# A change to a kernel

A Trainium2 kernel in Tile. Each change is traced through the code before it is run; then its result is given, and at the end why.

## The inputs

From the reference program:

~~~python
D_MODEL = 2048
BATCH = 1
SEQ = 512
DEPTH = 1
HEAD_DIM = 128
D_ATTN = D_MODEL // 2
N_ATTN_HEADS = D_ATTN // HEAD_DIM
D_GMLP = D_MODEL - D_ATTN
N_GMLP_HEADS = D_GMLP // HEAD_DIM
D_MIX = D_ATTN + D_GMLP
CHUNK = 128
Q_BLOCK = 128
D_FF = 4 * D_MODEL
D_IN_PROJ = 3 * D_ATTN + N_ATTN_HEADS + 2 * D_GMLP
EPS = 1e-6
kernel_name = "hymba_fox_gmlp_hybrid_block"
_first_inputs = setup_inputs
_narrow_inputs = setup_inputs
~~~

The reference program's inputs, by name, type and shape:

~~~text
x: float32 [1, 512, 2048]
norm_mix_g: float32 [1, 2048]
w_in: float32 [1, 2048, 5128]
b_f: float32 [1, 8]
gmlp_ln_g: float32 [1, 1024]
gmlp_ln_b: float32 [1, 1024]
w_s: float32 [1, 8, 128, 128]
b_s: float32 [1, 8, 128]
attn_out_g: float32 [1, 1024]
gmlp_out_g: float32 [1, 1024]
w_out: float32 [1, 2048, 2048]
norm_ffn_g: float32 [1, 2048]
w_ff1: float32 [1, 2048, 8192]
w_ff2: float32 [1, 8192, 2048]
norm_final_g: float32 [2048]
~~~

## The kernel

This version passes the check below. Parts that the changes do not touch are left out, as marked.

~~~python
import math
from contextlib import ExitStack
import concourse.bass as bass
from concourse import mybir
from concourse.masks import make_identity
from concourse._compat import with_exitstack
F32 = mybir.dt.float32
F32R = mybir.dt.float32r
BF16 = mybir.dt.bfloat16
AF = mybir.ActivationFunctionType
ALU = mybir.AluOpType
AX = mybir.AxisListType
PE = mybir.EngineType.PE
P = 128
D = 2048
S = 512
NT = S // P
KT = D // P
DA = 1024
H = 8
DFF = 8192
NU = DFF // 512
# ... lines 23 to 26 left out
G_MIX, G_OUT, G_FFN, B_S, B_F, G_LAST = 0, 16, 32, 48, 56, 57
AHEAD = 3
@with_exitstack
def hybrid_block(ctx, tc, xT, win, wf_in, wout, w1, w2, cols_in, ln_in, ws_in, out):
    nc = tc.nc
    const = ctx.enter_context(tc.tile_pool(name="const", bufs=1))
# ... lines 33 to 52 stand in the diff
        return ps_mm.tile([P, 512], F32, tag="mm", name=name)
    def ax(name, which=0):
        return ps_ax.tile([P, 512], F32, tag=f"ax{which}", name=name)
    def f(ap):
        return ap.bitcast(F32)
    warm = t2("warm").bitcast(BF16)[:, 0:512]
    nc.vector.memset(warm, 0.0)
    nc.scalar.copy(sm.tile([P, 1], F32, tag="rs", name="act_warm"), warm[:, 0:1])
# ... lines 61 to 67 left out
    nc.gpsimd.memset(one_col, 1.0)
    mask = const.tile([P, P], F32, name="mask")
    nc.gpsimd.memset(mask, 0.0)
    nc.gpsimd.affine_select(out=mask, in_=mask, pattern=[[-1, P]], compare_op=ALU.is_ge,
                            fill=MASKED, base=0, channel_multiplier=1)
    cols = const.tile([P, 73], F32, name="cols")
# ... lines 74 to 81 stand in the diff
    def load_x(k, n, eng=None):
        (eng or nc.sync).dma_start(out=xr[k // 4][:, k % 4:k % 4 + n, :], in_=xT[k:k + n].rearrange("k p c -> p k c"))
    def split_x(k):
        t = xr[k // 4][:, k % 4, :]
        nc.scalar.copy(xh[k], t)
        nc.vector.tensor_tensor(xl[k], t, f(xh[k]), ALU.subtract)
    def square_x(k):
        t = xr[k // 4][:, k % 4, :]
        if k == 0:
            nc.scalar.activation(ss1, t, AF.Square)
        else:
            nc.scalar.activation(t, t, AF.Square)
            nc.gpsimd.tensor_tensor(ss1, ss1, t, ALU.add)
# ... lines 95 to 102 stand in the diff
        inv_root(r, pr[:, 0:NT], n, NT)
    def spread_parts(r, name):
        dg, dh, dl = t2(f"dg_{name}"), t2(f"dh_{name}", F32R), t2(f"dl_{name}", F32R)
        for tb in range(NT):
            nc.vector.tensor_scalar(dg[:, tb * P:(tb + 1) * P], ident, r[:, tb:tb + 1], None, ALU.mult)
        nc.scalar.copy(dh, dg)
        nc.vector.tensor_tensor(dl, dg, f(dh), ALU.subtract)
        return dh, dl
    def spread(dst, dh, dl, name):
        pb = ax(f"pb_{name}", 1)
# ... lines 113 to 115 left out
    def mm3(ps, ah, al, bh, bl, start, stop):
        nc.tensor.matmul(ps, lhsT=ah, rhs=bh, start=start, stop=False)
        nc.tensor.matmul(ps, lhsT=ah, rhs=bl, start=False, stop=False)
        nc.tensor.matmul(ps, lhsT=al, rhs=bh, start=False, stop=stop)
    def split_w(raw, gcol, name, pool, tags):
        wh = pool.tile([P, 512], F32R, tag=tags[0], name=f"wh_{name}")
        wl = pool.tile([P, 512], F32R, tag=tags[1], name=f"wl_{name}")
        if gcol is None:
            nc.scalar.copy(wh, raw)
            nc.vector.tensor_tensor(wl, raw, f(wh), ALU.subtract)
        else:
            g = cols[:, gcol:gcol + 1]
            nc.scalar.activation(wh, raw, AF.Copy, scale=g)
            nc.vector.scalar_tensor_tensor(wl, raw, g, f(wh), ALU.mult, ALU.subtract)
        return wh, wl
    def load_pair(src, name, parts=1):
        raw = raw_pool.tile([P, 2, 512], F32, tag="raw", name=f"raw_{name}")
        flat = raw.rearrange("p a b -> p (a b)")
# ... lines 134 to 138 left out
    def unit(name, src, piece, nk, gcol, act, feature_major, done, pre=None, split=None, post=None):
        units.append(dict(name=name, src=src, piece=piece, nk=nk, gcol=gcol, act=act,
                          feature_major=feature_major, done=done, pre=pre, split=split,
                          post=post))
    tasks = []
    def start_task(gen, wait=1):
        tasks.append([wait, gen])
    def tick():
        for t in list(tasks):
            t[0] -= 1
            if t[0] <= 0:
                try:
                    t[0] = next(t[1])
                except StopIteration:
                    tasks.remove(t)
    def run_units():
        steps = [(u, k) for u in units for k in range(u["nk"])]
        ready, raws = {}, {}
        def prepare(i):
            u, k = steps[i]
            if u["pre"]:
                u["pre"](k)
            if k % 2 == 0:
                raws[0] = load_pair(u["src"][u["piece"] + k // 2], f"{u['name']}_{k}", 2 if u["pre"] and i == 0 else 1)
            if u["split"]:
                u["split"](k)
            ready[i] = split_w(raws[0][:, k % 2, :], None if u["gcol"] is None else u["gcol"] + k,
                               f"{u['name']}_{k}", w_pool, ("wh", "wl"))
            if u["post"]:
                u["post"](k)
        n = 0
        for i, (u, k) in enumerate(steps):
# ... lines 171 to 175 left out
            wh, wl = ready.pop(i)
            ah, al = u["act"](k)
            for m in range(4):
                c = slice(m * P, (m + 1) * P)
                first, last = k == 0, k == u["nk"] - 1
# ... lines 181 to 188 left out
    def xact(k):
# ... lines 190 to 198 left out
    def v_done(half):
        def done(ps):
            vh, vl = s8(f"vh{half}", F32R), s8(f"vl{half}", F32R)
            for tb in range(NT):
                r = r1[:, tb:tb + 1]
                nc.scalar.activation(vh[:, tb, :], ps[tb], AF.Copy, scale=r)
                nc.vector.scalar_tensor_tensor(vl[:, tb, :], ps[tb], r, f(vh[:, tb, :]), ALU.mult, ALU.subtract)
            v_half[half] = (vh, vl)
            if half == 0:
                gates()
# ... lines 209 to 266 left out
    attn_h, attn_l = [None] * 2, [None] * 2
    def qk_done(u):
        def done(ps):
            qkh, qkl = s8(f"qkh{u}", F32R), s8(f"qkl{u}", F32R)
            for m in range(4):
                t = t2(f"qkt{u}_{m}")
                nc.vector.scalar_tensor_tensor(t, ps[m], 1.0 / math.sqrt(128.0) if m < 2 else 1.0, rB,
                                               ALU.mult, ALU.mult)
                nc.scalar.copy(qkh[:, m, :], t)
                nc.vector.tensor_tensor(qkl[:, m, :], t, f(qkh[:, m, :]), ALU.subtract)
            qk[u] = (qkh, qkl)
            heads.append(2 * u)
            heads.append(2 * u + 1)
# ... lines 280 to 288 left out
    def head_task(h):
# ... lines 290 to 302 left out
        def scores(qb):
            n = (qb + 1) * P
            q = slice(qb * P, n)
            pS = ax(f"pS{h}_{qb}")
            mm3(pS[:, 0:n], qkh[:, i, q], qkl[:, i, q], qkh[:, 2 + i, 0:n], qkl[:, 2 + i, 0:n], True, True)
            p[qb] = t2(f"p{h}_{qb}")
            mx = sm.tile([P, 2], F32, tag="mx", name=f"mx{h}_{qb}")
            m = mx[:, 0:1]
            if qb:
                nc.vector.tensor_tensor_reduce(p[qb][:, 0:qb * P], pS[:, 0:qb * P], nFk[:, 0:qb * P], 1.0, -3.0e38,
                                               ALU.add, ALU.max, accum_out=m)
            nc.vector.tensor_tensor_reduce(p[qb][:, q], pS[:, q], nFm[:, q], 1.0, m if qb else -3.0e38,
                                           ALU.add, ALU.max, accum_out=mx[:, 1:2])
            nFc = nFq[:, qb, h:h + 1]
            nc.vector.tensor_scalar(m, mx[:, 1:2], nFc, None, ALU.subtract)
            nc.vector.tensor_scalar(m, m, -1.0, nFc, ALU.mult, ALU.subtract)
            rs = sm.tile([P, 1], F32, tag="rs", name=f"rs{h}_{qb}")
            nc.scalar.activation(p[qb][:, 0:n], p[qb][:, 0:n], AF.Exp, bias=m, accum_out=rs)
            nc.vector.reciprocal(rs, rs)
            nc.vector.tensor_scalar(p[qb][:, 0:n], p[qb][:, 0:n], rs, None, ALU.mult)
        def transposes(qb):
            q = slice(qb * P, (qb + 1) * P)
            pT = ax(f"pT{h}_{qb}", 1)
            for kb in range(qb + 1):
                nc.tensor.transpose(pT[:, kb * P:(kb + 1) * P], p[qb][:, kb * P:(kb + 1) * P], ident)
            pTv = pT.rearrange("p (k c) -> p k c", c=P)[:, 0:qb + 1, :]
            nc.scalar.copy(pth[:, 0:qb + 1, q], pTv)
            nc.vector.tensor_tensor(ptl[:, 0:qb + 1, q], pTv, f(pth[:, 0:qb + 1, q]), ALU.subtract)
        scores(0)
        yield 1
        scores(1)
# ... lines 334 to 340 stand in the diff
        transposes(1)
        yield 1
        transposes(2)
        yield 1
        transposes(3)
        yield 3
        vh, vl = v_half[h // 4]
        pO = ax(f"pO{h}", 1)
        for kb in range(NT):
            c = slice(kb * P, S)
            mm3(pO[:, c], vh[:, kb, hc], vl[:, kb, hc], pth[:, kb, c], ptl[:, kb, c], kb == 0, kb == NT - 1)
        if h % 4 == 0:
            attnT[h // 4] = s8(f"attnT{h // 4}")
        a = attnT[h // 4][:, h % 4, :]
        nc.scalar.copy(a, pO)
        if h == 0:
            attnT["ss"] = const.tile([P, 512], F32, tag="ssum", name="ssa")
            nc.gpsimd.tensor_tensor(attnT["ss"], a, a, ALU.mult)
        else:
            sq = t2(f"sqa{h}")
            nc.gpsimd.tensor_tensor(sq, a, a, ALU.mult)
            nc.gpsimd.tensor_tensor(attnT["ss"], attnT["ss"], sq, ALU.add)
        if h == H - 1:
            yield 3
            r = sm.tile([P, NT], F32, tag="rt", name="rt_attn")
            sum_inv_root(r, attnT["ss"], DA, "attn")
            parts = spread_parts(r, "attn")
            yield 5
            spread(rA, *parts, "attn")
    def attn_split_task():
        for c in range(2):
            attn_h[c], attn_l[c] = s8(f"ah{c}", F32R), s8(f"al{c}", F32R)
            for j in range(4):
                nc.scalar.copy(attn_h[c][:, j, :], attnT[c][:, j, :])
                nc.vector.tensor_tensor(attn_l[c][:, j, :], attnT[c][:, j, :], f(attn_h[c][:, j, :]), ALU.subtract)
                yield 1
    def gelu_take(ps, dst):
        for tb in range(NT):
            nc.scalar.activation(dst[:, tb, :], ps[tb], AF.Copy, scale=r1[:, tb:tb + 1])
    def gelu_twice(z, name):
        w = t2(f"w{name}")
        nc.scalar.activation(w, z, AF.Square)
        nc.vector.scalar_tensor_tensor(w, w, 1.0 / GELU_B, z, ALU.add, ALU.mult)
        nc.scalar.activation(w, w, AF.Tanh, scale=GELU_C * GELU_B)
        nc.vector.scalar_tensor_tensor(z, w, 1.0, z, ALU.add, ALU.mult)
# ... lines 386 to 390 left out
    def spatial_weight(h):
        ws = sm.tile([P, P], F32, tag="sel", name=f"ws{h}", bufs=2)
        wsh = sm.tile([P, P], F32R, tag="wsh", name=f"wsh{h}", bufs=2)
        wsl = sm.tile([P, P], F32R, tag="wsl", name=f"wsl{h}", bufs=2)
# ... lines 395 to 397 left out
        nc.scalar.copy(wsh, ws)
        nc.vector.tensor_tensor(wsl, ws, f(wsh), ALU.subtract)
        gate_w[h] = wsh, wsl
    def zv_done(c):
        def done(ps):
            gv[c] = s8(f"gv{c}")
            gelu_take(ps, gv[c])
            start_task(zv_task(c))
        return done
    def zv_task(c):
        if c == 0:
            gate_w["ln"] = s8("ln")
            nc.scalar.dma_start(out=gate_w["ln"], in_=ln_in.broadcast_to([P, 4, 512]))
        for tb in range(NT):
            gelu_twice(gv[c][:, tb, :], f"zv{c}_{tb}")
            nc.vector.bn_stats(bn[:, tb, c, :], gv[c][:, tb, :])
            yield 1
# ... lines 415 to 420 left out
        yield 1
        for cc in range(2):
            gvh[cc], gvl[cc] = s8(f"gvh{cc}", F32R), s8(f"gvl{cc}", F32R)
            for tb in range(NT):
                g = gv[cc][:, tb, :]
                nc.vector.scalar_tensor_tensor(g, g, mv[:, tb, 0:1], ln[:, cc, :], ALU.subtract, ALU.mult)
                nc.vector.scalar_tensor_tensor(g, g, rstd[:, tb:tb + 1], ln[:, 2 + cc, :], ALU.mult, ALU.add)
                nc.scalar.copy(gvh[cc][:, tb, :], g)
                nc.vector.tensor_tensor(gvl[cc][:, tb, :], g, f(gvh[cc][:, tb, :]), ALU.subtract)
                yield 1
    ssg = const.tile([P, NT, 2], F32, name="ssg")
    rg = const.tile([P, NT], F32, name="rg")
    rG = const.tile([P, 512], F32, tag="rB", name="rG")
    gm_h, gm_l = [None] * 2, [None] * 2
    def zu_done(c):
        def done(ps):
            u = s8(f"u{c}")
            gelu_take(ps, u)
            start_task(mix_task(c, u))
        return done
    def mix_task(c, u):
        def mix(j):
            h = 4 * c + j
            hc = slice(j * P, (j + 1) * P)
            pm = ax(f"pm{h}").rearrange("p (t c) -> p t c", c=P)
            wsh, wsl = gate_w[h]
            mm3(pm, wsh, wsl, gvh[c][:, :, hc], gvl[c][:, :, hc], True, True)
            nc.vector.scalar_tensor_tensor(u[:, :, hc], pm, cols[:, B_S + h:B_S + h + 1], u[:, :, hc],
                                           ALU.add, ALU.mult)
        def turn(j):
            if j == 0:
                gm_h[c], gm_l[c] = s8(f"gh{c}", F32R), s8(f"gl{c}", F32R)
            pg = ax(f"pg{c}_{j}", 1 - j % 2)
            for tb in range(NT):
                nc.tensor.transpose(pg[:, tb * P:(tb + 1) * P], u[:, tb, j * P:(j + 1) * P], ident)
            nc.scalar.copy(gm_h[c][:, j, :], pg)
            nc.vector.tensor_tensor(gm_l[c][:, j, :], pg, f(gm_h[c][:, j, :]), ALU.subtract)
        for tb in range(NT):
            gelu_twice(u[:, tb, :], f"zu{c}_{tb}")
            spatial_weight(4 * c + tb) if tb < 2 else None
            yield 1
        yield 2
        mix(0)
        spatial_weight(4 * c + 2)
        yield 1
        mix(1)
        spatial_weight(4 * c + 3)
        yield 2
        mix(2)
        yield 1
# ... lines 471 to 474 left out
        yield 2
        turn(1)
        yield 1
        turn(2)
        for tb in range(NT):
            nc.scalar.activation(t2(f"sqg{c}_{tb}"), u[:, tb, :], AF.Square, accum_out=ssg[:, tb, c:c + 1])
        if c == 1:
            nc.vector.tensor_reduce(rg, ssg, axis=AX.X, op=ALU.add)
            inv_root(rg, rg, DA, NT, 4.0 * EPS)
            parts = spread_parts(rg, "gm")
        yield 1
        turn(3)
        if c == 1:
            yield 4
            spread(rG, *parts, "gm")
    oa = {}
    ffn = {}
    part = {}
# ... lines 493 to 499 stand in the diff
                nc.vector.tensor_tensor(o, ps[m], rA, ALU.mult)
                nc.gpsimd.tensor_tensor(o, o, f(xh[k]), ALU.add)
                nc.gpsimd.tensor_tensor(o, o, f(xl[k]), ALU.add)
# ... lines 503 to 518 stand in the diff
                else:
# ... lines 520 to 525 stand in the diff
    r2 = const.tile([P, NT], F32, name="r2")
    x2d = [dram.tile([P, NT, 512], F32, name=f"x2d{c}") for c in range(4)]
# ... lines 528 to 534 stand in the diff
            nc.sync.dma_start(out=x2d[c][:, :, m * P:(m + 1) * P], in_=xt.rearrange("p (t c) -> p t c", c=P))
# ... lines 536 to 651 stand in the diff
        def prepare(i):
# ... lines 653 to 671 stand in the diff
        def add_ps(c, op=ALU.add):
            def how(t, ps):
# ... lines 674 to 697 stand in the diff
            a = acc[th, q]
            for t in range(2):
                tb = 2 * th + t
                nc.vector.scalar_tensor_tensor(a[:, t, :], a[:, t, :], r2[:, tb:tb + 1], x2l[:, t, :],
                                               ALU.mult, ALU.add)
                nc.scalar.activation(x2l[:, t, :], a[:, t, :], AF.Square, accum_out=sums[:, tb, q:q + 1])
        def finish(th):
            tbs = slice(2 * th, 2 * th + 2)
            r = rl[:, tbs]
            nc.vector.tensor_reduce(r, sums[:, tbs, :], axis=AX.X, op=ALU.add)
            inv_root(r, r, D, 2)
            for q in range(4):
                for t in range(2):
                    a, rt = acc[th, q][:, t, :], rl[:, 2 * th + t:2 * th + t + 1]
                    if t:
                        nc.scalar.activation(a, a, AF.Copy, scale=rt)
                    else:
# ... lines 715 to 721 stand in the diff
                        for t in range(2):
                            c = 2 * jj + j
                            nc.tensor.transpose(ps[:, j * 256 + t * P:j * 256 + (t + 1) * P],
                                                acc[th, q][:, t, c * P:(c + 1) * P], ident)
                    for j in range(2):
                        k = 4 * q + 2 * jj + j
                        g = cols[:, G_LAST + k:G_LAST + k + 1]
                        d = y[:, 2 * jj + j, :]
                        if j:
                            nc.vector.tensor_scalar(d, ps[:, 256:512], g, None, ALU.mult)
                        else:
                            nc.scalar.activation(d, ps[:, 0:256], AF.Copy, scale=g)
                nc.sync.dma_start(out=out[q * 512:(q + 1) * 512, th * 256:(th + 1) * 256].rearrange("(m p) c -> p m c", p=P),
                                  in_=y)
                if q == 1:
                    yield 1
        banks, kept = {}, {}
        def evacuate(x, p):
            kc, n = units2[x]
            first, end = kc == 0, kc == LAST
            o = order_of(x)
            name = f"{x}_{p}"
            lo, hi = 2 * n, 2 * n + 1
            X, Y, Z = banks["X"], banks.get("Y"), banks.get("Z")
            def done(c):
                if end:
                    settle(*c, x2_for[c])
            if p == P1:
                kept[1], how = keep(f"k1_{x}")
                take(X, how)
                if end:
                    for c in ((0, lo), (0, hi), (1, hi), (1, lo)):
                        x2_for[c] = load_x2(*c)
            elif p == P2:
                add_kept((0, lo), kept[1], first, Y, ALU.add, ALU.add)
                done((0, lo))
            elif p == P6:
                kept[2], how = keep(f"k2_{x}")
                take(X, how)
            elif p == P5:
                kept[5], how = keep(f"k5_{x}")
                take(Z, how)
            elif p == P7:
                add_kept((1, hi), kept[5], first, X, ALU.subtract, ALU.add)
                if o is final:
                    take(X, add_ps((1, lo)))
                done((1, hi))
            elif p == P3:
                add_kept((0, hi), kept[2], first, Z, ALU.add, ALU.subtract)
                done((0, hi))
                if o is final:
                    start_task(finish(0), 1)
            elif p == P4:
                b = banks["W"] if o is final else X
                if first:
                    take(b, lambda t, ps: nc.scalar.copy(acc[1, lo][:, t, :], ps))
                else:
                    take(b, add_ps((1, lo)))
# ... lines 780 to 791 stand in the diff
        n_ready = 3
        for i, (x, p, h) in enumerate(groups):
            while n_ready < len(groups) and n_ready <= i + 2:
# ... lines 795 to 804 stand in the diff
                chain, new = "W", True
            if h == 0 and new:
                banks[chain] = [mm(f"b{chain}{x}_{t}") for t in range(2)]
            wh, wl = ready.pop(i)
            a = facs[kc, p]
            for j in range(2):
                for t in range(2):
                    c = slice(j * 256 + t * P, j * 256 + (t + 1) * P)
                    ah, al = a[:, h, c], a[:, h, 512 + j * 256 + t * P:512 + j * 256 + (t + 1) * P]
                    bh, bl = wh[:, j * 512:(j + 1) * 512], wl[:, j * 512:(j + 1) * 512]
                    start, stop = new and h == 0 and j == 0, h == 1 and j == 1
                    for w, (l, r) in enumerate(((ah, bh), (ah, bl), (al, bh))):
                        nc.tensor.matmul(banks[chain][t], lhsT=l, rhs=r, start=start and w == 0,
                                         stop=stop and w == 2, skip_group_check=True)
            if h == 1:
                evacuate(x, p)
                if n == 1:
                    load_factor(kc + 1, p)
            tick()
        while tasks:
            tick()
    def first_load(k):
# ... lines 827 to 829 left out
        elif k % 2 == 0:
            load_x(k, 2)
    def first_post(k):
# ... lines 833 to 837 left out
        if k == KT - 1:
            start_task(norm1_task(), AHEAD)
    def in_unit(i, name, feature_major, done, *hooks):
        unit(name, win, 8 * i, KT, G_MIX, xact, feature_major, done, *hooks)
# ... lines 842 to 848 left out
    in_unit(7, "zv1", False, zv_done(1))
    in_unit(8, "zu0", False, zu_done(0))
    in_unit(9, "zu1", False, zu_done(1))
    def a_unit(c):
        unit(f"oa{c}", wout, 8 * c, 8, G_OUT,
             lambda k: (attn_h[k // 4][:, k % 4, :], attn_l[k // 4][:, k % 4, :]), True, a_done(c))
# ... lines 855 to 876 stand in the diff
    return w.reshape(k // 256, 2, P, c // 512, 512).transpose(3, 0, 2, 1, 4).reshape(-1, P, 1024)
def kernel(**inputs):
    import numpy as _np
    import concourse.bacc as _bacc
    import concourse.tile as _tile
    from concourse import mybir as _mybir
# ... lines 883 to 893 left out
    forget = _np.zeros((1, P), a["b_f"].dtype)
    forget[0, 0:H] = forget[0, 32:32 + H] = a["b_f"][0]
    laid = {
        "xT": a["x"][0].T.reshape(KT, P, S),
        "win": _pieces(_np, _np.concatenate(order, axis=1)),
        "wf": w_in[:, 3 * DA:z0].reshape(KT, P, H).transpose(1, 0, 2),
        "wout": _pieces(_np, a["w_out"][0]),
        "w1": _pieces(_np, a["w_ff1"][0]),
        "w2": a["w_ff2"][0].reshape(NU, 2, 2, P, 4, 512).transpose(0, 4, 1, 3, 2, 5).reshape(-1, P, 1024),
        "cols": _np.concatenate([_np.concatenate(columns).reshape(56, P), forget, a["norm_final_g"].reshape(KT, P)]).T,
# ... lines 904 to 917 left out
~~~

## The check

Each version is built for the chip and then run in the instruction-level simulator with its race detector on. The run must end, and the outputs must be finite and agree with the reference within bounds. A version can fail by a data race, a semaphore race, a deadlock, NaN or inf, wrong values, a read of memory that it has not written, or a refusal by the build. The simulator fills memory that was never written with NaN and refuses most reads of bytes that still belong to an earlier tile. Tile gives a tile its slot at its first write; tiles of one tag take their slots in the order in which the code first writes them, while other ready work may be reordered; a deadlock over slots is found when the kernel is built. The race detector takes semaphore waits and drains, with what follows from them, as order. Queue order serves between TensorE's matmuls and transposes, except in the row-tile case below; on another engine it does not order a compute instruction's write after an earlier compute instruction's read, whatever the distance. It also counts as data races, when nothing orders them, two engines on one PSUM bank and 32-partition quadrant, reads included; two matmuls from different row tiles of one tiling mode into one bank and quadrant; and two Pool instructions in which different Q7 cores both read or both write the same 16 partitions, the cores being counted from each operand's start partition. A wait on an engine's compute instruction covers its earlier compute instructions. Most reads of SBUF or PSUM bytes last written under another tensor's name are refused, padding included.

## Change 1, to the kernel above

~~~diff
--- before.py
+++ after.py
@@ -33,20 +33,20 @@
     sm = ctx.enter_context(tc.tile_pool(name="sm", bufs=4))
     raw_pool = ctx.enter_context(tc.tile_pool(name="raw_pool", bufs=4))
     dram = ctx.enter_context(tc.tile_pool(name="dram", bufs=1, space=bass.MemoryType.DRAM))
-    early = ExitStack()
-    def early_pool(name, bufs):
-        return early.enter_context(tc.tile_pool(name=name, bufs=bufs, side="right", reuse_waits="tile"))
-    b_pool = ctx.enter_context(tc.tile_pool(name="b_pool", bufs=1))
-    xs_stack = ExitStack()
-    w_pool = xs_stack.enter_context(tc.tile_pool(name="w_pool", bufs=4, reuse_waits="tile"))
-    xs_pool = xs_stack.enter_context(tc.tile_pool(name="xs_pool", bufs=32, reuse_waits="tile"))
-    s8_pool = early_pool("s8_pool", 10)
-    t2_pool = early_pool("t2_pool", 7)
+    left_stack, right_stack = ExitStack(), ExitStack()
+    def pool(name, bufs, side, stack=ctx):
+        return stack.enter_context(tc.tile_pool(name=name, bufs=bufs, side=side, reuse_waits="tile"))
+    w_pool = pool("w_pool", 4, "left")
+    sl_pool = pool("sl_pool", 8, "left", left_stack)
+    sx_pool = pool("sx_pool", 2, "right")
+    b_pool = pool("b_pool", 1, "right", right_stack)
+    t2_pool = pool("t2_pool", 7, "right", right_stack)
+    sr_pool = pool("sr_pool", 8, "right", right_stack)
     ps_mm = ctx.enter_context(tc.tile_pool(name="ps_mm", bufs=6, space=bass.MemoryType.PSUM))
     ps_ax = ctx.enter_context(tc.tile_pool(name="ps_ax", bufs=1, space=bass.MemoryType.PSUM))
     ctx.enter_context(tc.manual_schedule(engines={PE}))
-    def s8(name, dtype=F32):
-        return s8_pool.tile([P, 4, 512], dtype, tag="s8", name=name)
+    def s8(name, dtype=F32, where=None):
+        return (where or sr_pool).tile([P, 4, 512], dtype, tag="s8", name=name)
     def t2(name, dtype=F32):
         return t2_pool.tile([P, 512], dtype, tag="t2", name=name)
     def mm(name):
@@ -74,8 +74,8 @@
     pwarm = ax("pwarm")
     for _ in range(12):
         nc.tensor.matmul(pwarm, lhsT=warm[:, 0:P], rhs=warm, start=True, stop=True)
-    xh = [xs_pool.tile([P, 512], F32R, tag="xs", name=f"xh{k}") for k in range(KT)]
-    xl = [xs_pool.tile([P, 512], F32R, tag="xs", name=f"xl{k}") for k in range(KT)]
+    xh4, xl4 = ([s8(f"{n}{c}", F32R, sl_pool) for c in range(4)] for n in ("xh", "xl"))
+    xh, xl = ([x4[k // 4][:, k % 4, :] for k in range(KT)] for x4 in (xh4, xl4))
     ss1 = const.tile([P, 512], F32, tag="ssum", name="ss1")
     xr = [s8(f"xr{c}") for c in range(4)]
     nc.scalar.dma_start(out=cols, in_=cols_in)
@@ -95,8 +95,8 @@
     def inv_root(dst, src, n, m, eps=EPS):
         nc.vector.tensor_scalar(dst, src, 1.0 / n, eps, ALU.mult, ALU.add)
         nc.gpsimd.tensor_tensor(dst, dst, neg_half[:, 0:1].broadcast_to([P, m]), ALU.pow)
-    def sum_inv_root(r, ss, n, name):
-        pr = ax(f"pr_{name}", 1)
+    def sum_inv_root(r, ss, n, name, bank=None):
+        pr = bank or ax(f"pr_{name}", 1)
         for tb in range(NT):
             nc.tensor.matmul(pr[:, tb:tb + 1], lhsT=ss[:, tb * P:(tb + 1) * P], rhs=one_col,
                              start=True, stop=True)
@@ -334,7 +334,7 @@
         yield 1
         scores(2)
         yield 1
-        pth, ptl = s8(f"pth{h}", F32R), s8(f"ptl{h}", F32R)
+        pth, ptl = s8(f"pth{h}", F32R, sx_pool), s8(f"ptl{h}", F32R, sx_pool)
         transposes(0)
         scores(3)
         yield 1
@@ -493,7 +493,7 @@
     def a_done(c):
         def done(ps):
             if c != 2:
-                oa[c] = s8(f"oa{c}")
+                oa[c] = s8(f"oa{c}", F32, sx_pool if c < 2 else None)
             for m in range(4):
                 k = 4 * c + m
                 o = part[k] = t2(f"part{k}") if c == 2 else oa[c][:, m, :]
@@ -503,16 +503,16 @@
         return done
     def g_done(c):
         def done(ps):
+            if c == 3:
+                stage["first"] = first_product()
+                next(stage["first"])
             if c == 2:
                 oa[c] = s8(f"oa{c}")
             for m in range(4):
                 k = 4 * c + m
                 o, t = oa[c][:, m, :], t2(f"x2_{k}")
-                g = cols[:, G_FFN + k:G_FFN + k + 1]
                 nc.vector.tensor_tensor(t, ps[m], rG, ALU.mult)
                 nc.vector.tensor_tensor(o, part[k], t, ALU.add)
-                nc.scalar.activation(xh[k], o, AF.Copy, scale=g)
-                nc.vector.scalar_tensor_tensor(xl[k], o, g, f(xh[k]), ALU.mult, ALU.subtract)
                 if k == 0:
                     ffn["ss"] = const.tile([P, 512], F32, tag="ssum", name="ssf")
                     nc.scalar.activation(ffn["ss"], o, AF.Square)
@@ -520,6 +520,14 @@
                     nc.scalar.activation(t, o, AF.Square)
                     nc.gpsimd.tensor_tensor(ffn["ss"], ffn["ss"], t, ALU.add)
             start_task(turn_x2(c), 6)
+            scale_x2(c)
+            if c < 2:
+                make_forms(c, range(NF))
+            elif c == 2:
+                make_forms(c, (A11, A12))
+            else:
+                make_forms(2, (S1, S2, S3, S4, A22))
+                make_forms(3, (A11, A12, S1, S2, S3, S4, A22))
             if c == 3:
                 start_task(norm2_task(), 6)
         return done
@@ -528,7 +536,7 @@
     def turn_x2(c):
         for m in range(4):
             xt = t2(f"x2t{c}_{m}")
-            pt = ax(f"px{c}_{m}", m % 2)
+            pt = mm(f"px{c}_{m}") if c == 3 else ax(f"px{c}_{m}", m % 2)
             for tb in range(NT):
                 nc.tensor.transpose(pt[:, tb * P:(tb + 1) * P], oa[c][:, m, tb * P:(tb + 1) * P], ident)
             nc.scalar.copy(xt, pt)
@@ -536,116 +544,199 @@
             yield 2
     def norm2_task():
         r = sm.tile([P, NT], F32, tag="rt", name="rt_ffn")
-        sum_inv_root(r, ffn["ss"], D, "ffn")
+        sum_inv_root(r, ffn["ss"], D, "ffn", mm("pr_ffn"))
         nc.vector.tensor_tensor(r2, r, r, ALU.mult)
         yield 1
     NF = 7
     A11, A12, A22, S1, S2, S3, S4 = range(NF)
+    P1, P2, P3, P4, P5, P6, P7 = range(1, 8)
+    left = {P1: A11, P2: A12, P3: S4, P4: A22, P5: S1, P6: S2, P7: S3}
+    usual = (P1, P2, P5, P6, P7, P3, P4)
     fac = [dram.tile([NF, P, 1024], F32, name=f"fac{u}") for u in range(NU)]
-    t1d = [dram.tile([2, P, 1024], F32, name=f"t1d{u}") for u in range(NU)]
-    t3d = [dram.tile([2, P, 1024], F32, name=f"t3d{u}") for u in range(NU)]
+    stage = {}
     here = tc.keep_in_program_order
+    def pairs(t):
+        return t.rearrange("p (q c) -> p q c", q=2)
+    t1d = [dram.tile([4, P, 512], F32, name=f"t1d{u}") for u in range(NU)]
+    t3d = [dram.tile([4, P, 512], F32, name=f"t3d{u}") for u in range(NU)]
+    def w1_block(u, j, c, n):
+        return w1[8 * u + 2 * j:8 * u + 2 * j + 2][:, :, c:c + n].rearrange("q p c -> p q c")
     def sums_task():
         for u in range(NU):
-            for n in range(2):
-                for e in range(2):
-                    c = slice(512 * e, 512 * (e + 1))
-                    b11, b12, b22 = (b_pool.tile([P, 512], F32, tag=f"b{i}", name=f"b{u}{n}{e}{i}") for i in range(3))
-                    for b, i in ((b12, 2), (b11, 0), (b22, 3)):
-                        here(nc.sync.dma_start(out=b, in_=w2[8 * u + 4 * n + i][:, c]))
-                    yield 2
-                    here(nc.vector.tensor_tensor(b11, b11, b12, ALU.add))
-                    here(nc.vector.tensor_tensor(b22, b22, b12, ALU.add))
-                    yield 2
-                    here(nc.sync.dma_start(out=t1d[u][n][:, c], in_=b11))
-                    here(nc.sync.dma_start(out=t3d[u][n][:, c], in_=b22))
-                    yield 3
-    mid = {}
-    late = ExitStack()
-    def open_mid():
-        early.close()
-        def pool(name, bufs, stack=ctx):
-            return stack.enter_context(tc.tile_pool(name=name, bufs=bufs, side="right", reuse_waits="tile"))
-        mid["f_lo"] = pool("f_lo", 1)
-        mid["w2"] = pool("w2_pool", 3)
-        mid["stage"] = pool("stage", 1, late)
-    def s8m(name, tag, dtype=F32, bufs=1):
-        return mid["stage"].tile([P, 4, 512], dtype, tag=tag, name=name, bufs=bufs)
-    def f1_done(u):
-        def done(ps):
-            if u == 0:
-                open_mid()
-            if u == NU - 1:
-                xs_stack.close()
-                mid["second"] = second_product()
-                next(mid["second"])
-            sq = s8m(f"sq{u}", "sq")
-            for m in range(4):
-                nc.scalar.activation(sq[:, m, :], ps[m], AF.Relu)
-                nc.scalar.activation(sq[:, m, :], sq[:, m, :], AF.Square)
-            start_task(factors_task(u, sq))
-        return done
-    def factors_task(u, sq):
-        def v(t):
-            return t.rearrange("p (j c) -> p j c", j=2)
-        a11, a21 = sq[:, 0:2, 0:256], sq[:, 0:2, 256:512]
-        a12, a22 = sq[:, 2:4, 0:256], sq[:, 2:4, 256:512]
-        s = s8m(f"s{u}", "s")
-        s1, s2, s3, s4 = (v(s[:, i, :]) for i in range(4))
-        form = [a11, a12, a22, s1, s2, s3, s4]
+            for j in range(4):
+                b11, b12, b22 = (b_pool.tile([P, 512], F32, tag=f"b{i}", name=f"b{u}{j}{i}") for i in range(3))
+                for b, c in ((b12, 256), (b11, 0), (b22, 768)):
+                    here(nc.sync.dma_start(out=pairs(b), in_=w1_block(u, j, c, 256)))
+                yield 2
+                here(nc.vector.tensor_tensor(b11, b11, b12, ALU.add))
+                here(nc.vector.tensor_tensor(b22, b22, b12, ALU.add))
+                yield 1
+                here(nc.sync.dma_start(out=t1d[u][j], in_=b11))
+                here(nc.sync.dma_start(out=t3d[u][j], in_=b22))
+                yield 2
+    forms, x2g = {}, {}
+    def scale_x2(c):
+        xg, sx = s8(f"xg{c}", F32, sx_pool), s8(f"sx{c}", F32, sx_pool)
+        for m in range(4):
+            k = 4 * c + m
+            nc.scalar.activation(xg[:, m, :], oa[c][:, m, :], AF.Copy, scale=cols[:, G_FFN + k:G_FFN + k + 1])
+        xv = xg.rearrange("p (i r) c -> p r i c", r=2)
+        a11, a12, a21, a22 = (xv[:, r, :, t:t + 256] for t in (0, 256) for r in range(2))
+        s1, s2, s3, s4 = (pairs(sx[:, i, :]) for i in range(4))
+        nc.vector.tensor_tensor(s1, a21, a22, ALU.subtract)
+        nc.vector.tensor_tensor(s2, s1, a11, ALU.subtract)
+        nc.vector.tensor_tensor(s3, a11, a21, ALU.subtract)
+        nc.vector.tensor_tensor(s4, a12, s2, ALU.add)
+        x2g[c] = [a11, a12, a22, s1, s2, s3, s4]
+    def make_forms(c, which):
+        for i in which:
+            if c % 2 == 0:
+                forms[i, c // 2] = (sr_pool if c // 2 else sl_pool).tile([P, 4, 2, 256], F32R, tag="s8", name=f"form{i}_{c}")
+            t = forms[i, c // 2][:, 2 * (c % 2):2 * (c % 2) + 2]
+            nc.scalar.copy(t[:, :, 0, :], x2g[c][i])
+            nc.vector.tensor_tensor(t[:, :, 1, :], x2g[c][i], f(t[:, :, 0, :]), ALU.subtract)
+    def first_product():
+        groups = [(u, j, p) for u in range(NU) for j in range(4) for p in usual]
+        blocks, ready, banks = {}, {}, {}
+        def load(u, j):
+            if u >= NU:
+                return
+            b11, t1, t3 = (pairs(t2(f"{n}_{u}{j}")) for n in ("b11", "t1", "t3"))
+            r = raw_pool.tile([P, 2, 512], F32, tag="raw", name=f"r{u}{j}")
+            nc.sync.dma_start(out=b11, in_=w1_block(u, j, 0, 256))
+            nc.sync.dma_start(out=r, in_=w1_block(u, j, 512, 512))
+            nc.sync.dma_start(out=t1, in_=pairs(t1d[u][j]))
+            nc.sync.dma_start(out=t3, in_=pairs(t3d[u][j]))
+            blocks[u, j] = {P1: b11, P2: r[:, :, 0:256], P3: r[:, :, 256:512], P4: t1, P5: t1, P6: t1, P7: t3}
+        def prepare(i):
+            u, j, p = groups[i]
+            b = blocks[u, j]
+            if p == P6:
+                nc.vector.tensor_tensor(b[P6], b[P6], b[P3], ALU.add)
+            if p == P4:
+                nc.vector.tensor_tensor(b[P4], b[P4], b[P2], ALU.add)
+            wh = w_pool.tile([P, 512], F32R, tag="wh", name=f"fh{u}{j}_{p}")
+            wl = w_pool.tile([P, 512], F32R, tag="wl", name=f"fl{u}{j}_{p}")
+            nc.scalar.copy(pairs(wh), b[p])
+            nc.vector.tensor_tensor(pairs(wl), b[p], pairs(f(wh)), ALU.subtract)
+            ready[i] = wh, wl
+            if p == P4:
+                load(*divmod(4 * u + j + 2, 4))
+        sq = {}
+        def square(t):
+            nc.scalar.activation(t, t, AF.Relu)
+            nc.scalar.activation(t, t, AF.Square)
+        def evacuate(u, p):
+            ps = banks[p]
+            if p == P1:
+                sq["a"], sq["b"] = s8(f"sqa{u}_", F32, sx_pool), s8(f"sqb{u}_", F32, sx_pool)
+            a0, a1, a2, a3 = (sq["a"][:, i, :] for i in range(4))
+            b0, b1, b2, b3 = (sq["b"][:, i, :] for i in range(4))
+            add = nc.vector.tensor_tensor
+            if p == P1:
+                nc.scalar.copy(a0, ps)
+            elif p == P2:
+                add(a1, a0, ps, ALU.add)
+                square(a1)
+            elif p == P5:
+                nc.scalar.copy(a2, ps)
+            elif p == P6:
+                add(a3, a0, ps, ALU.add)
+            elif p == P7:
+                add(b0, a3, ps, ALU.add)
+                add(b1, a2, b0, ALU.subtract)
+                square(b1)
+            elif p == P3:
+                add(b2, a2, ps, ALU.add)
+                add(b2, b2, a3, ALU.subtract)
+                square(b2)
+            else:
+                add(b0, b0, ps, ALU.add)
+                square(b0)
+                start_task(factors_task(u, [a1, b2, b1, a0, a3, a2, b3], b0))
+        load(0, 0)
+        load(0, 1)
+        for i in range(3):
+            prepare(i)
+        yield
+        n_ready = 3
+        for i, (u, j, p) in enumerate(groups):
+            while n_ready < len(groups) and n_ready <= i + 3:
+                prepare(n_ready)
+                n_ready += 1
+            if j == 0:
+                banks[p] = ax(f"q{u}_{p}", 0 if p == P3 else 1) if p in (P3, P4) else mm(f"q{u}_{p}")
+            if i == len(groups) - 1:
+                stage["second"] = second_product()
+            wh, wl = ready.pop(i)
+            a = forms[left[p], j // 2]
+            for q in range(2):
+                ah, al = a[:, 2 * (j % 2) + q, 0, :], a[:, 2 * (j % 2) + q, 1, :]
+                for m in range(2):
+                    c = slice(q * 256 + m * P, q * 256 + (m + 1) * P)
+                    d = banks[p][:, m * 256:(m + 1) * 256]
+                    for w, (l, r) in enumerate(((wh, ah), (wl, ah), (wh, al))):
+                        nc.tensor.matmul(d, lhsT=l[:, c], rhs=r, start=j == 0 and q == 0 and m == 0 and w == 0,
+                                         stop=j == 3 and q == 1 and w == 2, skip_group_check=True)
+            if i == len(groups) - 1:
+                next(stage["second"])
+            if j == 3:
+                evacuate(u, p)
+            if i % 2:
+                tick()
+    def factors_task(u, form, a21):
+        a11, a12, a22, s1, s2, s3, s4 = form
         def put(i):
-            t = mid["stage"].tile([P, 2, 512], F32R, tag="fc", name=f"fc{u}_{i}", bufs=3)
-            h, l = v(t[:, 0, :]), v(t[:, 1, :])
-            nc.scalar.copy(h, form[i])
-            nc.vector.tensor_tensor(l, form[i], f(h), ALU.subtract)
+            t = raw_pool.tile([P, 2, 512], F32R, tag="raw", name=f"fc{u}_{i}")
+            nc.scalar.copy(t[:, 0, :], form[i])
+            nc.vector.tensor_tensor(t[:, 1, :], form[i], f(t[:, 0, :]), ALU.subtract)
             nc.sync.dma_start(out=fac[u][i], in_=f(t).rearrange("p a c -> p (a c)"))
-        nc.gpsimd.tensor_tensor(s1, a21, a22, ALU.subtract)
-        nc.gpsimd.tensor_tensor(s3, a11, a21, ALU.subtract)
+        yield 1
+        nc.vector.tensor_tensor(s1, a21, a22, ALU.subtract)
+        nc.vector.tensor_tensor(s3, a11, a21, ALU.subtract)
         for i in (A11, A12):
+            put(i)
             yield 1
+        nc.vector.tensor_tensor(s2, s1, a11, ALU.subtract)
+        nc.vector.tensor_tensor(s4, a12, s2, ALU.add)
+        for i in (A22, S1, S3, S2, S4):
             put(i)
-        nc.gpsimd.tensor_tensor(s2, s1, a11, ALU.subtract)
-        nc.gpsimd.tensor_tensor(s4, a12, s2, ALU.add)
-        for i in (A22, S1, S3, S2, S4):
             yield 1
-            put(i)
     def second_product():
-        def pool(name, bufs):
-            return ctx.enter_context(tc.tile_pool(name=name, bufs=bufs, reuse_waits="tile"))
-        acc_pool = pool("acc_pool", 1)
-        s_pool = pool("s_pool", 3)
-        f_hi = pool("f_hi", 1)
-        raw2 = pool("raw2", 5)
-        f_lo, w2_pool = mid["f_lo"], mid["w2"]
+        left_stack.close()
+        right_stack.close()
+        w2_pool = pool("w2_pool", 3, "left")
+        f_lo = pool("f_lo", 1, "left")
+        raw2a = pool("raw2a", 2, "left")
+        acc_pool = pool("acc_pool", 1, "right")
+        f_hi = pool("f_hi", 1, "right")
+        raw2b = pool("raw2b", 2, "right")
+        y_pool = pool("y_pool", 5, "right")
         acc = {(th, q): acc_pool.tile([P, 2, 512], F32, name=f"acc{th}{q}") for th in range(2) for q in range(4)}
         NK = NU // 2
         LAST = NK - 1
-        P1, P2, P3, P4, P5, P6, P7 = range(1, 8)
-        left = {P1: A11, P2: A12, P3: S4, P4: A22, P5: S1, P6: S2, P7: S3}
-        usual = (P1, P2, P5, P6, P7, P3, P4)
         final = (P1, P2, P5, P6, P3, P7, P4)
         units2 = [(kc, n) for kc in range(NK) for n in range(2)]
         def order_of(x):
             return final if units2[x] == (LAST, 1) else usual
         groups = [(x, p, h) for x in range(len(units2)) for p in order_of(x) for h in range(2)]
         raws, facs, ready = {}, {}, {}
-        B11, B21, B22, T1, T3 = range(5)
-        source = {P1: B11, P2: B21, P3: B22, P4: T1, P5: T1, P6: T1, P7: T3}
-        follows = {P1: (0, T3), P6: (1, B11), P7: (1, B21), P3: (1, T1), P4: (1, B22)}
+        B11, B12, B21, B22 = range(4)
+        source = {P1: B11, P2: B21, P3: B22, P4: B21, P5: B11, P6: B11, P7: B12}
+        follows = {P6: B11, P7: B12, P3: B22, P4: B21}
         def load(x, b, h):
             if x >= len(units2):
                 return
             kc, n = units2[x]
-            u = 2 * kc + h
-            t = (raw2 if b in (T1, B22) else raw_pool).tile([P, 2, 512], F32, tag="raw", name=f"raw{x}_{b}_{h}")
-            piece = {B11: w2[u * 8 + 4 * n], B21: w2[u * 8 + 4 * n + 1], B22: w2[u * 8 + 4 * n + 3],
-                     T1: t1d[u][n], T3: t3d[u][n]}[b]
+            row, col = divmod(b, 2)
+            where = {B21: raw2a, B22: raw2b}.get(b, raw_pool)
+            t = where.tile([P, 2, 512], F32, tag="raw", name=f"raw{x}_{b}_{h}")
             raws[x, b, h] = t.rearrange("p a b -> p (a b)")
-            nc.sync.dma_start(out=raws[x, b, h], in_=piece)
+            nc.sync.dma_start(out=raws[x, b, h], in_=w2[((2 * kc + h) * 4 + 2 * n + col) * 2 + row])
         def load_factor(kc, p):
             if kc >= NK:
                 return
-            t = (f_hi if p in (P3, P4) else f_lo).tile([P, 2, 1024], F32R, tag=f"fac{p}", name=f"fac{kc}_{p}")
+            t = (f_hi if p in (P7, P3, P4) else f_lo).tile([P, 2, 1024], F32R, tag=f"fac{p}", name=f"fac{kc}_{p}")
             for h in range(2):
                 nc.sync.dma_start(out=f(t)[:, h, :], in_=fac[2 * kc + h][left[p]])
             facs[kc, p] = t
@@ -653,19 +744,22 @@
             x, p, h = groups[i]
             def raw(b):
                 return raws[x, b, h]
+            if p == P5:
+                nc.vector.tensor_tensor(raw(B11), raw(B11), raw(B12), ALU.add)
             if p == P6:
-                nc.vector.tensor_tensor(raw(T1), raw(T1), raw(B22), ALU.add)
+                nc.vector.tensor_tensor(raw(B11), raw(B11), raw(B22), ALU.add)
+            if p == P7:
+                nc.vector.tensor_tensor(raw(B12), raw(B12), raw(B22), ALU.add)
             s = raw(source[p])
             wh = w2_pool.tile([P, 1024], F32R, tag="wh", name=f"wh{x}_{p}_{h}")
             wl = w2_pool.tile([P, 1024], F32R, tag="wl", name=f"wl{x}_{p}_{h}")
             nc.scalar.copy(wh, s)
             nc.vector.tensor_tensor(wl, s, f(wh), ALU.subtract)
             if p == P6:
-                nc.vector.tensor_tensor(raw(T1), raw(T1), raw(B21), ALU.add)
+                nc.vector.tensor_tensor(raw(B21), raw(B21), raw(B11), ALU.add)
             ready[i] = wh, wl
             if p in follows:
-                ahead, b = follows[p]
-                load(x + ahead, b, h)
+                load(x + 1, follows[p], h)
         def take(bank, how):
             for t in range(2):
                 how(t, bank[t])
@@ -674,24 +768,24 @@
                 nc.vector.tensor_tensor(acc[c][:, t, :], acc[c][:, t, :], ps, op)
             return how
         def keep(name):
-            s = s_pool.tile([P, 2, 512], F32, tag="s", name=name)
+            s = [w_pool.tile([P, 512], F32, tag=tag, name=f"{name}_{tag}") for tag in ("wh", "wl")]
             def how(t, ps):
-                nc.scalar.copy(s[:, t, :], ps)
+                nc.scalar.copy(s[t], ps)
             return s, how
         def add_kept(c, s, first, bank, ps_op, s_op):
-            if first:
-                for t in range(2):
-                    if ps_op is ALU.subtract:
-                        nc.vector.tensor_tensor(acc[c][:, t, :], s[:, t, :], bank[t], ALU.subtract)
-                    else:
-                        nc.vector.tensor_tensor(acc[c][:, t, :], bank[t], s[:, t, :], s_op)
-            else:
-                take(bank, add_ps(c, ps_op))
-                nc.vector.tensor_tensor(acc[c], acc[c], s, s_op)
+            for t in range(2):
+                a = acc[c][:, t, :]
+                if not first:
+                    nc.vector.tensor_tensor(a, a, bank[t], ps_op)
+                    nc.vector.tensor_tensor(a, a, s[t], s_op)
+                elif ps_op is ALU.subtract:
+                    nc.vector.tensor_tensor(a, s[t], bank[t], ALU.subtract)
+                else:
+                    nc.vector.tensor_tensor(a, bank[t], s[t], s_op)
         sums = const.tile([P, NT, 4], F32, name="sums")
         rl = const.tile([P, NT], F32, name="rl")
         def load_x2(th, q):
-            t = late_pool["y"].tile([P, 2, 512], F32, tag="y", name=f"x2l{th}{q}")
+            t = y_pool.tile([P, 2, 512], F32, tag="y", name=f"x2l{th}{q}")
             nc.sync.dma_start(out=t, in_=x2d[q][:, 2 * th:2 * th + 2, :])
             return t
         def settle(th, q, x2l):
@@ -715,7 +809,7 @@
                         nc.vector.tensor_scalar(a, a, rt, None, ALU.mult)
             yield 3
             for q in range(4):
-                y = late_pool["y"].tile([P, 4, 256], F32, tag="y", name=f"y{th}{q}")
+                y = y_pool.tile([P, 4, 256], F32, tag="y", name=f"y{th}{q}")
                 for jj in range(2):
                     ps = mm(f"pt{th}{q}{jj}")
                     for j in range(2):
@@ -780,12 +874,13 @@
                 done((1, lo))
                 if o is final:
                     start_task(finish(1), 1)
-        x2_for, late_pool = {}, {}
-        for p in usual:
+        x2_for = {}
+        for p, b in ((P1, B11), (P2, B21), (P5, B12), (P6, B22)):
             load_factor(0, p)
-            if p in (P1, P2, P5, P6):
-                for h in range(2):
-                    load(0, {P1: B11, P2: B21, P5: T1, P6: B22}[p], h)
+            for h in range(2):
+                load(0, b, h)
+        for p in (P7, P3, P4):
+            load_factor(0, p)
         for i in range(3):
             prepare(i)
         yield
@@ -795,10 +890,6 @@
                 prepare(n_ready)
                 n_ready += 1
             kc, n = units2[x]
-            if x == 2 and not late_pool:
-                assert not tasks, tasks
-                late.close()
-                late_pool["y"] = ctx.enter_context(tc.tile_pool(name="y_pool", bufs=7, side="right", reuse_waits="tile"))
             chain = {P1: "X", P6: "X", P7: "X", P4: "X", P2: "Y", P5: "Z", P3: "Z"}[p]
             new = p in (P1, P2, P5)
             if p == P4 and order_of(x) is final:
@@ -855,22 +946,16 @@
     def g_unit(c):
         unit(f"og{c}", wout, 8 * c + 4, 8, G_OUT + 8,
              lambda k: (gm_h[k // 4][:, k % 4, :], gm_l[k // 4][:, k % 4, :]), True, g_done(c))
-    a_unit(0)
-    a_unit(1)
-    g_unit(0)
-    g_unit(1)
-    a_unit(2)
-    a_unit(3)
-    g_unit(2)
-    g_unit(3)
-    def f1_unit(u):
-        unit(f"f{u}", w1, 8 * u, KT, None, xact, True, f1_done(u))
-    for u in range(NU):
-        f1_unit(u)
+    for c in range(4):
+        a_unit(c)
+    for c in range(4):
+        g_unit(c)
     start_task(attention_task())
     start_task(sums_task(), 18)
     run_units()
-    for _ in mid["second"]:
+    for _ in stage["first"]:
+        pass
+    for _ in stage["second"]:
         pass
 def _pieces(np, w):
     k, c = w.shape
~~~

### Trace

1. The hunks, in order.
- Pools: `xs_pool` and the 10-slot `s8_pool` go. `sl_pool` (8), `sx_pool` (2) and `sr_pool` (8) all use tag "s8", 8 KiB a slot. `left_stack` and `right_stack` replace `xs_stack` and `early`.
- `xh`/`xl` become slices of eight `sl_pool` tiles.
- `sum_inv_root` takes an optional bank.
- `pth`/`ptl` move to `sx_pool`.
- `a_done`: `oa[0]` and `oa[1]` move to `sx_pool`; `oa[3]` goes to `sr_pool`.
- `g_done`: in-place `xh`/`xl` scaling is replaced by `scale_x2` and `make_forms`; `first_product` starts at c == 3.
- `turn_x2(3)` and `norm2_task` use "mm" banks.
- The main block: `sums_task` sums w1, `first_product` is new, factors go through `raw_pool`, the second product has new pools and sums w2 in SBUF.
- `prepare`, `keep`, `add_kept`, `load_x2`, `finish`, and the initial loads follow the new tiles.
- Unit order becomes a0 to a3, then g0 to g3; f1 units are removed.

2. Space, first phase, in KiB. Before: b 6, w 16, xs 64, s8 80, t2 14 = 180. After: w 16, sl 64, sx 16, b 6, t2 14, sr 64 = 180. No growth.

3. Space, second phase. The left side frees 64 (sl); `w2_pool` 3×2×4 = 24, `f_lo` 4×8 = 32, `raw2a` 8 total 64. The right side frees 6+14+64 = 84; `acc_pool` 32, `f_hi` 24, `raw2b` 8, `y_pool` 20 total 84. Both fit exactly.

4. Does the Winograd algebra hold for w1? Piece 8u+2j+q holds row parity r in columns r*512, so offsets 0, 256, 512, 768 are B11, B12, B21, B22. `t1` is B11+B12 and `t3` is B22+B12. P6 uses t1+B22 and P4 adds B21 to that. With s1 = a21-a22, s2 = s1-a11, s3 = a11-a21, s4 = a12+s2, the products give C11 = p1+p2, C12 = p5+p3-(p1+p6), C21 = p1+p6+p7+p4, C22 = p5-(p1+p6+p7). `evacuate` computes exactly these: a1, b2, b0, b1. Values close.

5. PSUM flags in `first_product`: `start` only at j, q, m, w all 0. The Trainium skill's PSUM page says first_mm clears the whole bank's bits on the written quadrants, so the m = 1 half finds clear bits and overwrites. All are TensorE writes in program order. Closes.

6. "mm" tag: five q-banks (P1, P2, P5, P6, P7) stay open from j = 0 to j = 3, leaving one of 6 slots. `px3_m` and `pr_ffn` pass through that one, each evacuated by ACT or a Vector op before the next. It closes if a freed slot may be reused irrespective of rotation, as giving a slot at first write suggests.

7. Are `t1d`/`t3d` written before they are loaded? Block b is stored near tick 18+5b+3. About 224 ticks precede `first_product` if each step ticks (that line is among those left out); then 3.5 ticks per block. Block 63 is stored near tick 336 and loaded near 439. Closes on that count.

8. "s8" tag in `sx_pool`, 2 slots. First writes in code order: the heads' `pth{h}`, `ptl{h}`; then `oa0` in `a_done(0)`; `oa1` in `a_done(1)`; then `xg0` and `sx0` in `g_done(0)`; `xg1`, `sx1` and those of c = 2 and 3 later; then `sqa`, `sqb`.
After the heads are done, `oa[c] = s8(f"oa{c}", F32, sx_pool if c < 2 else None)` puts `oa0` in one slot and `oa1` in the other. All a-units come before all g-units: `for c in range(4): a_unit(c)` then `for c in range(4): g_unit(c)`. So both are live when `g_done(0)` runs.

9. Can either slot free before `xg0` needs one? `scale_x2(0)` does `xg, sx = s8(f"xg{c}", F32, sx_pool), s8(f"sx{c}", F32, sx_pool)`, and its first write is `nc.scalar.activation(xg[:, m, :], oa[c][:, m, :], AF.Copy, ...)`.
That instruction reads `oa0`, so `oa0` is released only after it (and after `turn_x2(0)`). The instruction cannot start without a slot, so waiting for `oa0` is waiting for itself.
`oa1` is the other candidate. `part[k]` for k = 4..7 is a view of `oa[1]`; it is read and overwritten in `g_done(1)`, and then read by `scale_x2(1)` into `xg1`. `xg1` is later than `xg0` in the same tag, so it cannot take a slot first. `oa1` therefore waits for `xg0`.
Is there a third slot? `pool("sx_pool", 2, "right")` gives two, and `s8` uses one tag "s8" for all. Reordering other ready work cannot help, since every release runs through `xg0`.

10. Could `oa0` have left `sx_pool`? `o = part[k] = t2(f"part{k}") if c == 2 else oa[c][:, m, :]` writes each sum into `oa[c]` for c = 0, 1, and `g_done` adds in place through `o = oa[c][:, m, :]`. Only c = 2 has its tile created in `g_done`. The cycle stands, on every schedule.

11. The remaining `sr_pool` and `sl_pool` counts. At a3, ah/al and gh/gl fill 8 `sr_pool` slots; `oa3` is written after the last attn matmuls, freeing four. Seven forms in `sl_pool` replace xh/xl, whose last reader is `a_done(3)`. These close.

12. The end of the first product: `next(stage["second"])` follows the last matmuls, so the forms have had their last read before the pools close. Four `raw_pool` slots then hold B11 and B12 halves; `fc15_*` waits until P6 is prepared, which depends on no fc15. No cycle there.

13. New operands: Vector ops take at most one PSUM input (`add(a1, a0, ps, ...)`), and Pool touches no PSUM. No build refusal is seen in the printed lines.

14. Weighing: the algebra, space and PSUM use close. The two-slot `sx_pool` asks for a third live tile at `xg0`, whose producer itself reads the occupant. That is a certain slot cycle, to be found when the kernel is scheduled at build, before any simulated value. Forecast: a deadlock.

Verdict before the run: it deadlocks (chance of passing: 4 in 100).

### Result

The version deadlocked.

~~~text
DeadlockException: Deadlock detected!
Tile wsh6_4779 (needed by I-4783, InstTensorCopy from kernel.py::398) is waiting for a slot of tag 'wsh' of pool 'sm' (bufs=2); all of that tag's slots are held by wsh4_4623, wsh5_4659.
Tile al1_4587 (needed by I-4589, InstTensorTensor from kernel.py::375) is waiting for a slot of tag 's8' of pool 'sr_pool' (bufs=8); all of that tag's slots are held by ah0_4471, ah1_4586, al0_4472, attnT1_2720, gh0_4444, gl0_4445, gvh1_4023, gvl1_4024.
Tile wh_oa0_4_4667 (needed by I-4669, InstActivation from kernel.py::128) is waiting for a slot of tag 'wh' of pool 'w_pool' (bufs=4); all of that tag's slots are held by wh_oa0_0_4539, wh_oa0_1_4570, wh_oa0_2_4592, wh_oa0_3_4629.
Tile ps_oa0_2_4635 (needed by I-4643, InstMatmult from kernel.py::117) is waiting for a slot of tag 'mm' of pool 'ps_mm' (bufs=6); all of that tag's slots are held by ps_oa0_0_4633, ps_oa0_1_4634, ps_zu1_0_4198, ps_zu1_1_4199, ps_zu1_2_4200, ps_zu1_3_4201.
Tile b721_4845 (needed by I-4847, InstDMACopy from kernel.py::569) is waiting for a slot of tag 'b1' of pool 'b_pool' (bufs=1); all of that tag's slots are held by b711_4707.
Tile raw_oa1_4_4875 (needed by I-4876, InstDMACopy from kernel.py::136) is waiting for a slot of tag 'raw' of pool 'raw_pool' (bufs=4); all of that tag's slots are held by raw_oa0_4_4665, raw_oa0_6_4717, raw_oa1_0_4753, raw_oa1_2_4813.
If the tiles on a line above must be live at the same time, raise bufs= for their tag or give some of them another tag.
  line 999, in kernel: with _tile.TileContext(nc) as tc:
~~~

## Trying a fix

Line two counts `sr_pool`: `attnT1`, `ah0`, `al0`, `ah1`, `gh0`, `gl0`, `gvh1`, `gvl1` fill eight slots; `al1` is ninth. `attnT1` needs `al1`'s write. `u1`, likely next of that tag, queues behind it, so `ps_zu1` banks stay held, and mixing cannot free `gvh1`/`gvl1`. The fault comes from cutting ten slots to `sr_pool = pool("sr_pool", 8, ...)`; `pth`/`ptl` left, yet their two slots stand idle after the heads. A repair can lend one: `al1` suits, leaving `attnT1`'s slot for `u1`. `sx_pool` then holds `al1` and `oa0`, so `oa1` needs another home: `sl_pool`, where `a_done(0)` ends `xh0`/`xl0`. `xg` and `sx` of c < 2 go to `sr_pool`.

~~~diff
--- before.py
+++ after.py
@@ -370,5 +370,5 @@
     def attn_split_task():
         for c in range(2):
-            attn_h[c], attn_l[c] = s8(f"ah{c}", F32R), s8(f"al{c}", F32R)
+            attn_h[c], attn_l[c] = s8(f"ah{c}", F32R), s8(f"al{c}", F32R, sx_pool if c else None)
             for j in range(4):
                 nc.scalar.copy(attn_h[c][:, j, :], attnT[c][:, j, :])
@@ -494,5 +494,5 @@
         def done(ps):
             if c != 2:
-                oa[c] = s8(f"oa{c}", F32, sx_pool if c < 2 else None)
+                oa[c] = s8(f"oa{c}", F32, {0: sx_pool, 1: sl_pool}.get(c))
             for m in range(4):
                 k = 4 * c + m
@@ -577,5 +577,6 @@
     forms, x2g = {}, {}
     def scale_x2(c):
-        xg, sx = s8(f"xg{c}", F32, sx_pool), s8(f"sx{c}", F32, sx_pool)
+        where = sr_pool if c < 2 else sx_pool
+        xg, sx = s8(f"xg{c}", F32, where), s8(f"sx{c}", F32, where)
         for m in range(4):
             k = 4 * c + m
~~~

No pool grows. `sr_pool` peaks at eight before the a-units; at `g_done(0)` it holds four gate tiles, `oa3`, `xg0` and `sx0`, seven. `sl_pool` holds `oa1` and seven forms, eight. `sx_pool` holds `al1` and `oa0`, later `xg2` and `sx2`. The risk is `g_done(3)`: `sx3` waits for a form that waits for `oa2`, whose last transposes come later, and left-out timing lines matter. No cycle shows, so passing is more likely than not. Chance of passing: 72 in 100.

The patched version passed the check.

The pass confirms that the three hunks together remove the deadlock, for the check alone, since the patched version was not run on a chip. The fault is cured: every live tile has a slot, and no pool grew. None of the hunks was tested alone. Some freedom goes: `al1` now waits for a slot of the heads' `pth`/`ptl`, and `oa1` for one of `xh`/`xl`. By the same count `ah1` could have moved instead of `al1`, which no run tried.

## Why change 1 failed

The rule that decides is the check's: a tile gets its slot at its first write, and within one tag in code order. Before the change one pool of 10 slots served everything, so the slots of `pth`/`ptl` passed to the split and gate tiles once the heads were done. The change gives those two slots to `sx_pool` and leaves them idle there until `oa0`.

`gvh1`/`gvl1` cannot leave early either: `mix` of c = 1 reads them and needs `u`, whose writer `gelu_take` comes later. TensorE keeps program order, so the output matmuls that would release the split tiles come later still. The message's remaining lines look like consequences.

A second shortage lay behind the first, by the same rule: `oa0` and `oa1` fill `sx_pool` when `xg0` asks for a slot. No run showed it alone. The patch moves both `oa1` and the scaled tiles of c < 2 out of that pool.

On a chip. The build stops while the instructions are being ordered, so no program exists and nothing reaches a chip.

The trace in hindsight. Right outcome by a wrong first cause. Steps 8 and 9 decided it, blaming `xg0` against `oa0`/`oa1` in the two-slot `sx_pool`. The build's message names `sr_pool` at `al1` and has no `sx_pool` line.

Step 11 is false in "These close": it counted eight only at a3. While attention is being split, before oa0, nine tiles are live against 8 slots.

Step 14 is false in calling `xg0` the cycle that the build would find. That cycle does follow from the printed code, but no run showed it; the patched version removes it too, taking `xg0`/`sx0` from `sr_pool`. Steps 6, 7 and 12, whose lines the patch leaves alone, are borne out by the pass, although step 7 rested on unseen tick placement.

To carry over. When a change splits one pool into several, count the live tiles of each new pool at every phase boundary, including old inputs not yet released and the next unit's outputs, and follow each holder's release through PSUM banks and program order.
